# A change to a kernel

A Trainium2 kernel in raw Bass. Each change is traced through the code before it is run; then its result is given, and at the end why.

## The inputs

From the reference program:

~~~python
D_MODEL = 1024
BATCH = 1
SEQ = 512
DEPTH = 2
N_MIXERS = 2
N_A_LAYERS = (DEPTH + 1) // 2
N_B_LAYERS = DEPTH // 2
GDN_HEADS = 8
GDN_DK = 128
GDN_DV = 128
GDN_CONV = 4
GDN_CHUNK = 64
GDN_HK = GDN_HEADS * GDN_DK
GDN_HV = GDN_HEADS * GDN_DV
GDN_IN = 2 * GDN_HK + 2 * GDN_HV + 2 * GDN_HEADS
GDN_CONV_CH = 2 * GDN_HK + GDN_HV
DSW_GROUPS = ((128, 1), (512, 4), (2048, 16))
DSW_N_GROUPS = len(DSW_GROUPS)
DSW_HEADS = 8
DSW_DH = 64
DSW_HG = DSW_HEADS * DSW_DH
DSW_IN = 3 * DSW_N_GROUPS * DSW_HG
REL_BUCKETS = 32
REL_MAX_DIST = 2048
REL_HEADS = DSW_N_GROUPS * DSW_HEADS
FFN_HIDDEN = -(-8 * D_MODEL // (3 * 256)) * 256
RMS_EPS = 1e-6
HEAD_DIM = 64
ROPE_THETA = 10000.0
NORM_EPS = 1e-6
NEG = -1e30
BRANCH_W = D_MODEL // 2
N_BRANCH = 4
NSA_HEADS = BRANCH_W // HEAD_DIM
NSA_KV = 2
NSA_R = NSA_HEADS // NSA_KV
CMP_LEN = 32
CMP_STRIDE = 16
CMP_HIDDEN = 256
SEL_LEN = 64
SEL_TOPK = 16
NSA_WINDOW = 512
SEL_Q_CHUNK = 32
FORCE_BONUS = 1e3
SWA_KV = 2
Q_BLOCK = 128
def setup_inputs(seed=0):
    out = dict(first_inputs(seed))
    for name, value in second_inputs(seed + 1).items():
        if name != "x":
            out[name + "_2"] = value
    return out
def setup_inputs(seed=0):
    import zlib
    import numpy as np
    out = dict(_drawn_inputs(seed))
    spreads = {}
    factors = {'norm_mix': 2.973,
     'gdn_out_norm': 4.472,
     'dsw_q_norm': 27.738,
     'dsw_k_norm': 21.986,
     'swa_sinks_2': 200.0,
     'conv_b_2': 200.0,
     'conv_ln_b_2': 200.0,
     'ffn_conv_b_2': 69.671,
     'norm_ffn': 6.61,
     'rel_bias': 3.225,
     'norm_mix_pre_2': 4.893,
     'norm_mix_post_2': 28.946,
     'norm_ffn_pre_2': 13.969,
     'norm_ffn_post_2': 28.574,
     'nsa_cmp_pos_2': 60.165,
     'conv_ln_g_2': 64.0,
     'pool_scale_2': 11.294,
     'nsa_cmp_w1_2': 2.726}
    for name, (base, spread) in spreads.items():
        noise = np.random.default_rng([zlib.crc32(name.encode()), seed]).standard_normal(out[name].shape)
        drawn = base * np.exp(spread * noise) if base else spread * noise
        out[name] = jnp.asarray(drawn.astype(out[name].dtype))
    for name, factor in factors.items():
        out[name] = (out[name] * factor).astype(out[name].dtype)
    return out
~~~

## The kernel

This version passes the check below. Parts that the changes do not touch are left out, as marked.

~~~python
import math
from contextlib import ExitStack, contextmanager
import numpy as np
import concourse.bass as bass
from concourse import mybir
from concourse.alu_op_type import AluOpType as ALU
F32 = mybir.dt.float32
ACT = mybir.ActivationFunctionType
LOG_AND_EXP, GELU, SILU = 6, 11, 18
NEG_TOP = -3.0e38
AX = mybir.AxisListType
ds = bass.ds
P = 128
S = 512
D = 1024
KT = D // P
# ... lines 17 to 27 left out
WG, WH, WD = 3, 8, 64
WHG = WH * WD
# ... lines 30 to 40 left out
SLOT = 4096
# ... lines 42 to 103 left out
class Links:
# ... lines 105 to 110 left out
class Core:
    def __init__(self, nc, ctx, ins, out):
        self.nc, self.ins, self.out = nc, ins, out
# ... lines 114 to 118 left out
        self.kept = nc.dram_tensor("residual", (P, KT, S), F32, kind="Internal").ap()
# ... lines 120 to 124 left out
        self.slots = [sb(f"weight_slot{i}", [P, SLOT]) for i in range(2)]
# ... lines 126 to 137 left out
        self.ps = ctx.enter_context(nc.psum_tensor("psum", [P, 8, 512], F32))
        self.places = {}
    def next_sems(self):
        return list(self.banks[1 - self.turn])
# ... lines 142 to 160 left out
def stream_weights(sp, c, steps, loads, loaded, done, first=0, ahead=0):
    with sp.Fori(0, (steps - ahead) // 2) as i:
        for s in range(2):
            sp.wait_ge(done, i * 2 + (first + ahead + s + 1))
            for dst, src in loads(i * 2 + (ahead + s), c.slots[s]):
                sp.dma_start(dst, src).then_inc(loaded[s], 16)
def multiply_steps(pe, c, steps, dmas, loaded, done, freed, tiles, kt, weights, moving, ready=None, ready_from=0,
                   first=0, landed=0):
    if not first:
        pe.sem_inc(done, 2)
    with pe.Fori(0, steps // 2) as i:
        for s in range(2):
            pe.wait_ge(loaded[s], i * (16 * dmas) + (landed + 16 * dmas))
            pe.wait_ge(freed, i * 2 + (first + s + 1))
            for t in range(tiles):
                for k in range(kt):
                    if ready is not None and t == 0 and s == 0:
                        pe.wait_ge(ready, ready_from + k + 1)
                    last = c.nc.tensor.matmul(c.ps[:, 4 * s + t, :], weights(c.slots[s], t, k),
                                              moving(k), start=(k == 0), stop=(k == kt - 1))
# ... lines 181 to 184 left out
def columns(w, n0, n):
    return w.rearrange("(k p) n -> p k n", p=P)[:, :, ds(n0, n)]
def set_up(c, ring, w_ab, resets, scalars):
    nc, ins = c.nc, c.ins
# ... lines 189 to 202 left out
    for layer in range(DEPTH):
        pos = ins["nsa_cmp_pos_2"]
        vectors(f"cmp_pos{layer}", (pos[layer, 0, :, :], pos[layer, 1, :, :]))
    loads, at = [], 0
# ... lines 207 to 223 left out
    with c.stage(x_rows=[P, TT, D]) as (block, sems, x_rows):
# ... lines 225 to 228 left out
        row, cond_rows = x_rows[:, 0, 0:512], c.slots[0][0:KT, 2 * D:2 * D + P]
# ... lines 230 to 234 left out
        def _(sp):
# ... lines 236 to 239 left out
            for n in range(0, ADA_FIRST, 2):
                ada.load(sp, ring, n)
# ... lines 242 to 245 left out
            for n in range(len(ring), ADA_FIRST + ADA_ROWS):
                sp.wait_ge(ada.multiplied, n - len(ring) + 1)
                ada.load(sp, ring, n)
# ... lines 249 to 275 left out
        def _(act):
# ... lines 277 to 282 left out
            act.dma_start(w_ab[:, :, :], columns(ins["gdn_w_in"][0, :, :], GCH + GHK, 2 * GH)).then_inc(c.rows_loaded, 16)
# ... lines 284 to 288 left out
            for n in range(1, ADA_FIRST, 2):
                ada.load(act, ring, n)
            for t in range(TT):
                act.wait_ge(x_loaded[t], 16)
                nc.scalar.activation(c.slots[0][:, 0:D], x_rows[:, t, :], ACT.Square,
# ... lines 294 to 299 left out
            for n in range(ADA_FIRST, len(ring)):
                ada.load(act, ring, n)
# ... lines 302 to 324 left out
class Modulation:
    WIDE, CENTRE = P // 2, P // 2 - 1
    def __init__(self, c, sems, rows=5, columns=7):
        self.c, self.rows, self.columns = c, rows, columns
        self.spaced, self.multiplied, self.kept, self.turned, self.biased = sems
        self.standing = c.slots[1][:, 3 * D:4 * D].rearrange("p (k n) -> p k n", k=KT)
# ... lines 331 to 335 left out
    def load(self, engine, ring, n):
        engine.dma_start(ring[n % len(ring)], columns(self.c.ins["w_ada"][n // ADA_TILES, :, :], n % ADA_TILES * 512, 512)
                         ).then_inc(self.c.ada_loaded[n % len(ring)], 16)
# ... lines 339 to 345 left out
    def keep(self, dve, n, row):
        dve.wait_ge(self.multiplied, n)
        self.c.nc.vector.tensor_copy(row, self.c.ps[:, self.rows, :]).then_inc(self.kept, 1)
    def turn(self, pe, n, row):
        c, nc = self.c, self.c.nc
        pe.wait_ge(self.kept, 1)
        for t in range(4):
            last = nc.tensor.matmul(c.ps[:, self.columns, t:4 * n:4], row[:, t * P:(t + 1) * P], c.halves_added[:, 0:n], start=True, stop=True)
        last.then_inc(self.turned, 1)
    def add_bias(self, dve, first, n):
        c, b = self.c, self.c.column("b_ada")
        dve.wait_ge(self.turned, 1)
        c.nc.vector.tensor_tensor(c.mod[:, 4 * first:4 * (first + n)], c.ps[:, self.columns, 0:4 * n],
                                  c.vec[:, b + 4 * first:b + 4 * (first + n)], ALU.add).then_inc(self.biased, 1)
        dve.wait_ge(self.biased, 1)
def vector_rows(c):
    return c.slots[1][:, 0:8 * P].rearrange("p (t n) -> p t n", t=8)
# ... lines 363 to 369 left out
class Norm:
    def __init__(self, c, sems, diagonal, gain, shift=None, bank=0):
# ... lines 372 to 379 left out
    def tensor(self, pe):
        c, nc = self.c, self.c.nc
        if self.diagonal is not None:
            pe.wait_ge(self.diagonal_ready, 1)
            nc.tensor.matmul(c.ps[:, self.bank, :], c.ones[:, :], self.diagonal[:, :], start=True, stop=True).then_inc(self.spread, 1)
# ... lines 385 to 397 left out
class RowStats:
# ... lines 399 to 411 left out
    def tensor(self, pe):
        c, nc = self.c, self.c.nc
        for j, part in enumerate(self.parts(pe)):
            last = nc.tensor.matmul(c.ps[:, self.bank, :], c.ones[:, :], part, start=(j == 0), stop=(j == 2))
        last.then_inc(self.spread, 1)
# ... lines 417 to 430 left out
    def begin(self, dve):
        dve.sem_inc(self.summed, 1)
# ... lines 433 to 440 left out
class ProjectOut:
    def __init__(self, c, load, kt, moving, loaded, done, freed, **before):
        self.c, self.load, self.kt, self.moving = c, load, kt, moving
        self.loaded, self.done, self.freed, self.before = loaded, done, freed, before
        self.first = before.get("first", 0)
    @staticmethod
    def tile(slot, kt):
        return slot[:, SLOT - kt * P:SLOT].rearrange("p (k n) -> p k n", k=kt)
    def sync(self, sp, ahead=0):
        stream_weights(sp, self.c, KT, lambda n, slot: [(self.tile(slot, self.kt), self.load(n))],
            self.loaded, self.done, self.first, ahead)
    def tensor(self, pe):
        multiply_steps(pe, self.c, KT, 1, self.loaded, self.done, self.freed, 1, self.kt,
                       lambda slot, t, k: self.tile(slot, self.kt)[:, k, :], self.moving, **self.before)
    def vector(self, dve, finish, stats):
        def tile(n, s):
            dve.wait_ge(self.done, n + (self.first + 3))
            finish(n, self.c.ps[:, 4 * s, :]).then_inc(self.freed, 1)
        stats.begin(dve)
        with dve.Fori(0, stats.LAST // 2) as i:
            for s in range(2):
                tile(i * 2 + s, s)
                stats.add_tile(dve, i * 2 + s, s)
        for s in range(2):
            tile(stats.LAST + s, s)
    def scalar(self, act, stats):
        load_table(self.c.nc, act, LOG_AND_EXP)
        for n in range(KT):
# ... lines 469 to 477 stand in the diff
        def _(pool):
            pool.sem_inc(next_cleared, 1)
        @block.sync
# ... lines 481 to 487 stand in the diff
            stats.tensor(pe)
            keep_busy(c, pe, BUSY_BANK, 2)
        @block.scalar
        def _(act):
            out.scalar(act, stats)
        @block.vector
        def _(dve):
            dve.sem_inc(out.freed, 2)
            out.vector(dve, finish, stats)
def add_gated(c, layer, part):
    g = modulation(c, layer, part)
    return lambda n, psum: c.nc.vector.scalar_tensor_tensor(
        c.x[:, ds(n, 1), :], psum, c.mod[:, ds(n + g, 1)], c.x[:, ds(n, 1), :], ALU.mult, ALU.add)
class SevenProducts:
# ... lines 502 to 513 left out
        self.loaded = sems[0:2]
        self.before = 0
        self.folded, self.half_done, self.done, self.combined, self.t_in, self.t_hidden, self.multiplied, self.link = sems[2:10]
# ... lines 517 to 519 left out
        at = {"b11": 0, "b21": 0, "b22": 1, "t3": 1}
# ... lines 521 to 526 left out
    def tile_in(c, s, g):
        return c.slots[s][:, g * D:(g + 1) * D].rearrange("p (k n) -> p k n", k=KT)
    def sync(self, sp, load_in, load_out, ahead=False):
        c = self.c
        skip = 1 if ahead else 0
        with sp.Fori(0, self.KH - skip) as i:
            for s in range(2):
                sp.wait_ge(self.done, i * 2 + (s + 1 + 2 * skip))
                for g in range(2):
                    sp.dma_start(self.tile_in(c, s, g), load_in(i * P + (s * self.KH + skip) * P, g)).then_inc(self.loaded[s], 16)
        with sp.Fori(0, self.PAIRS // 2) as i:
            for j in range(6):
                s, m = j % 2, j // 3
                k0, kc = self.CHUNKS[j % 3]
                sp.wait_ge(self.done, i * 6 + (FT + j + 1))
                for b in range(self.BLOCKS):
                    sp.dma_start(self.block(c.slots[s], b, kc).rearrange("p (k n) -> p k n", k=kc),
                                 load_out(i * (2 * P) + (m * P + (b // 2) * (self.PAIRS * P)), (b % 2) * self.KH + k0, kc)
                                 ).then_inc(self.loaded[s], 16)
# ... lines 546 to 549 left out
    def gpsimd(self, pool, whole=False, lead=False):
        c, nc = self.c, self.c.nc
        def fold(s, kc, before):
            b = lambda n: self.block(c.slots[s], n, kc)
# ... lines 554 to 561 left out
        if whole:
            pool.sem_inc(self.folded, 4 * self.WHOLE)
        if lead:
            pool.sem_inc(self.folded, 4)
# ... lines 566 to 578 left out
        c, nc, at = self.c, self.c.nc, slice(q * self.HALF, (q + 1) * self.HALF)
# ... lines 580 to 585 left out
    def whole_steps(self, pe, tail, ready):
# ... lines 587 to 602 left out
        for s in range(2):
# ... lines 604 to 606 left out
            pe.sem_inc(self.half_done, 1)
    def begin(self, pe):
        pe.sem_inc(self.done, 2)
    def lead_step(self, pe, ready):
# ... lines 611 to 618 left out
        pe.sem_inc(self.half_done, 1)
    def tensor(self, pe, ready, second_free=None, whole=False, lead=False):
        c, nc = self.c, self.c.nc
        late = whole or lead
        ORDER = ((self.P1, self.A11, "b11"), (self.P2, self.A12, "b21"), (self.P6, self.S2, "t2"), (self.P7, self.S3, "t3"),
                 (self.P4, self.A22, "t4"), (self.P5, self.S1, "t1"), (self.P3, self.S4, "b22"))
        def products(s, bank, hidden, k0, kc, begin, end, folds, first=False):
            for r, b, name in ORDER:
                if r == self.P6:
                    pe.wait_ge(self.folded, folds)
                if first and r in (self.P6, self.P7, self.P4):
                    pe.wait_ge(self.t_in, {self.P6: 2, self.P7: 4 if late else 3, self.P4: 3 if late else 4}[r])
                for k in range(kc):
                    if first and not late and r in (self.P1, self.P2):
                        pe.wait_ge(ready, k + 1 + (KT // 2) * (r == self.P2))
                    last = nc.tensor.matmul(c.ps[:, 4 * bank + r // 2, (r % 2) * self.HALF:(r % 2 + 1) * self.HALF],
                                            c.slots[s][:, b * 512 + k * P:b * 512 + (k + 1) * P],
                                            self.operand(hidden, name, k0 + k),
                                            start=(begin and k == 0 and (r % 2 == 0 or not hidden)), stop=(end and k == kc - 1 and (r % 2 == 1 or r == self.P4 or not hidden)))
                if r == self.P4 and end:
                    last.then_inc(self.half_done, 1)
            last.then_inc(self.done, 1)
        if not whole:
            self.begin(pe)
        if lead:
            self.lead_step(pe, ready)
            pe.wait_ge(self.loaded[1], self.landed_in(0))
            if second_free is not None:
                pe.wait_ge(second_free, 2)
            products(1, 1, False, 0, KT // 2, True, True, 8, first=True)
        with pe.Fori(int(late), self.KH) as i:
            for s in range(2):
                pe.wait_ge(self.loaded[s], self.landed_in(i))
                pe.wait_ge(self.combined, i * 8 + (4 * s + 4))
                if s == 1 and second_free is not None:
                    pe.wait_ge(second_free, 2)
                products(s, s, False, 0, KT // 2, True, True, i * 8 + (4 * s + 4), first=(s == 0))
        with pe.Fori(0, self.PAIRS // 2) as i:
            for j in range(6):
                m, part = j // 3, j % 3
                k0, kc = self.CHUNKS[part]
                pe.wait_ge(self.loaded[j % 2], self.landed_out(i, j))
                if part == 0:
                    pe.wait_ge(self.combined, i * 8 + (4 * FT + 4 * m + 4))
                pe.wait_ge(self.t_hidden, 4 * (k0 + kc))
                products(j % 2, m, True, k0, kc, part == 0, part == 2, i * 24 + (4 * FT + 4 * j + 4))
# ... lines 665 to 695 left out
    def whole_taken(self, dve):
        dve.sem_inc(self.combined, 4)
        dve.sem_inc(self.link, 4)
# ... lines 699 to 711 left out
    def combine(self, dve, n, bank, half, full, c1, c2):
# ... lines 713 to 722 left out
        else:
            dve.wait_ge(self.first_copied, n + 1)
            dve.sem_inc(self.link, 1)
# ... lines 726 to 741 left out
def first_ffn_weights(c, sp, layer):
    for s in range(2):
        for g in range(2):
            sp.dma_start(SevenProducts.tile_in(c, s, g), columns(c.ins["w_ffn_in"][layer, :, :], s * (FT // 2) * P + g * F1, P)
                         ).then_inc(c.next_sems()[(LOAD0, LOAD1)[s]], 16)
class LayerAhead:
# ... lines 748 to 750 left out
        self.c, self.layer, self.scratch = c, layer, scratch
# ... lines 752 to 787 left out
    def load_half(self, act, half, column):
        tile = columns(self.c.ins["w_ada"][self.layer, :, :], column, 512)
        act.dma_start(self.tile[:, half, :, :], tile[:, half * (KT // 2):(half + 1) * (KT // 2), :]).then_inc(self.half_loaded[half], 16)
    def scale_rows(self, dve, q, u, part):
        c, nc = self.c, self.c.nc
        to = self.scaled[:, ds(q, 1), :]
        if part == 0:
            dve.wait_ge(self.half_loaded[u], q * 16 + 16)
        for at in (2 * part, 2 * part + 1):
# ... lines 797 to 803 left out
        if part == 1:
            dve.wait_ge(self.link, q * KT + (4 * u + 4))
            dve.sem_inc(self.taken, 1)
# ... lines 807 to 816 left out
        at, b = 4 * ADA_TILES * self.layer, c.column("b_ada") + 4 * ADA_TILES * self.layer
# ... lines 818 to 821 left out
def swiglu(c, layer, ahead=None):
    nc = c.nc
    w_in, w_out = c.ins["w_ffn_in"][layer, :, :], c.ins["w_ffn_out"][layer, :, :]
    with c.nc.sbuf_tensor(f"ffn_hidden{layer}", [P, FT, S], F32) as hidden:
        with c.stage(gate=[P, 2, S], up=[P, 2, S], total=[P, S], square=[P, 2, S], sums_in=[P, 3, KT // 2, S // 2],
# ... lines 827 to 836 left out
            def _(sp):
                ffn.sync(sp, lambda n0, g: columns(w_in, n0 + g * F1, P), lambda n0, k0, kc: columns(w_out, n0, P)[:, k0:k0 + kc, :],
# ... lines 839 to 900 left out
            def _(dve):
                dve.sem_inc(ffn.combined, 8)
# ... lines 903 to 905 left out
                def first_tile():
# ... lines 907 to 911 left out
                    dve.sem_inc(ffn.combined, 4)
                    dve.sem_inc(ffn.link, 4)
# ... lines 914 to 934 left out
                add = add_gated(c, layer, 5)
# ... lines 936 to 950 left out
def gdn_rows(c, layer, decay_rows, decay_cols, ring, w_ab, resets, scalars):
    nc = c.nc
    G, E, B = range(3)
    with c.stage(stacked=[P, S], work=[GH, 4, S], root=[P, S]) as (block, sems, stacked, work, root):
# ... lines 955 to 966 left out
        def _(sp):
            pair_weights(c, sp, 0, 0, c.first_head)
            sp.dma_start(c.kept, c.x[:, :, :]).then_inc(c.x_kept, 16)
# ... lines 970 to 1046 left out
def pair_weights(c, engine, n, pair, loaded):
    for g in range(2):
        engine.dma_start(SevenProducts.tile_in(c, pair, g),
                         columns(c.ins["gdn_w_in"][0, :, :], n * P + (2 * pair + g) * GHK, P)).then_inc(loaded, 16)
class HeadProducts(SevenProducts):
    def __init__(self, c, sems):
        self.c = c
        self.loaded = sems[0:2]
        self.folded, self.half_done, self.done, self.combined, self.t_in, self.link = sems[2:8]
        self.sums_in = c.x[:, 0:6, :].rearrange("p a s -> p (a s)").rearrange("p (j k n) -> p j k n", j=3, k=KT // 2)
        self.work = c.x[:, 6:8, :].rearrange("p a s -> p (a s)").rearrange("p (j n) -> p j n", j=4)
    def sync(self, sp):
        pair_weights(self.c, sp, 0, 1, self.loaded[1])
        with sp.Fori(0, GH - 1) as i:
            for pair in range(2):
                sp.wait_ge(self.done, i * 2 + (pair + 1))
                pair_weights(self.c, sp, i + 1, pair, self.loaded[pair])
    def fold(self, pool, n, pair):
        nc, b, at = self.c.nc, lambda j: self.block(self.c.slots[pair], j), n * 8 + 4 * pair
# ... lines 1066 to 1080 left out
    def multiply(self, pe, n, pair, which, first=False):
        c, nc, at = self.c, self.c.nc, n * 8 + 4 * pair
        OPERANDS = {self.P1: (self.A11, "b11"), self.P2: (self.A12, "b21"), self.P6: (self.S2, "t2"), self.P7: (self.S3, "t3"),
                    self.P4: (self.A22, "t4"), self.P5: (self.S1, "t1"), self.P3: (self.S4, "b22")}
        for r in which:
# ... lines 1086 to 1099 left out
            for k in range(KT // 2):
                last = nc.tensor.matmul(c.ps[:, r // 2, (r % 2) * self.HALF:(r % 2 + 1) * self.HALF],
                                        self.block(c.slots[pair], b)[:, k * P:(k + 1) * P], self.operand(False, name, k),
# ... lines 1103 to 1112 left out
        nc, p, at, step = self.c.nc, self.product, n * 8 + 4 * pair, n * 2 + pair
# ... lines 1114 to 1125 left out
        nc, p, at, step = self.c.nc, self.product, n * 8 + 4 * pair, n * 2 + pair
# ... lines 1127 to 1133 left out
def gdn_heads(c, st, decay_rows, decay_cols):
    nc = c.nc
    G, E, B = range(3)
    with c.stage(two_qkv=[P, 2, 3, S], root=[P, 2, S], picks=[BETA_ROWS.stop, 2, P], hot=[BETA_ROWS.stop, GH], chunkmask=[P, P]) as (
# ... lines 1138 to 1141 left out
        (consts, freed, filtered, convolved, silued, squared, summed, rooted, normed,
# ... lines 1143 to 1160 left out
        def _(pe):
            def head(n, s, follow):
# ... lines 1163 to 1168 left out
                pe.wait_ge(freed, n + 2)
# ... lines 1170 to 1215 left out
        def _(act):
            cw = c.column("gdn_conv")
            act.wait_ge(consts, 48)
            def filter_tile(n, s, t):
                if t == 0:
                    act.wait_ge(freed, n + 1)
# ... lines 1222 to 1237 left out
            def head(n, s, follow):
                qkv = two_qkv[:, s, :, :]
                act.wait_ge(freed, n + 2)
# ... lines 1241 to 1266 left out
        def _(dve):
            cw = c.column("gdn_conv")
            dve.sem_inc(freed, 2)
# ... lines 1270 to 1285 left out
            def head(n, s, follow):
# ... lines 1287 to 1330 left out
                nc.vector.tensor_tensor(far[:, :, 0:HC], made[HC:P, :, HC:P], decay[HC:P, :, HC:P], ALU.mult).then_inc(freed, 1)
# ... lines 1332 to 1343 left out
def gdn_core(c, layer, st, tu, uu):
# ... lines 1345 to 1347 left out
    with c.stage(levels=[P, LEVELS, HC], masked=[P, 2, S], pairs=[P, 2, S], inner=[P, 2, S], scaled=[P, ADA_LATE, S],
# ... lines 1349 to 1377 left out
        def _(sp):
            sp.dma_start(levels[:, :, :], c.const("levels").rearrange("p (l n) -> p l n", l=LEVELS)).then_inc(consts, 16)
            sp.dma_start(c.x[:, :, :], c.kept).then_inc(x_back, 16)
# ... lines 1381 to 1393 left out
        def _(pool):
# ... lines 1395 to 1405 left out
            pool.sem_inc(next_cleared, 1)
# ... lines 1407 to 1419 left out
            for k in range(KT):
# ... lines 1421 to 1428 left out
                if at == KT // 2 - 1:
                    pool.wait_ge(pool_link, 2 * k + 1)
                    pool.wait_ge(taken, 2 * POOL_ROW + half)
                    pool.sem_inc(taken, 1)
        @block.tensor
        def _(pe):
            pe.sem_inc(out.done, 2)
# ... lines 1436 to 1577 left out
            with pe.Fori(0, KT // 2) as i:
                for s in range(2):
                    pe.wait_ge(out.loaded[s], i * 16 + 16)
                    pe.wait_ge(out.freed, i * 2 + (s + 1))
                    for k in range(GH):
                        if s == 0 and k % HALF == 0:
                            pe.wait_ge(gated, 2 * NCH - 1 + k // HALF)
                        last = nc.tensor.matmul(c.ps[:, 4 * s, :], out.tile(c.slots[s], GH)[:, k, :], og[:, k, :],
# ... lines 1586 to 1644 left out
        def _(dve):
            dve.sem_inc(out.freed, 2)
# ... lines 1647 to 1659 left out
            def scale_row(i, k):
# ... lines 1661 to 1669 left out
                if at == KT // 2 - 1:
                    dve.wait_ge(ada_link, i * KT + (k + 1))
                    dve.sem_inc(taken, 1)
# ... lines 1673 to 1732 left out
            out.vector(dve, add_gated(c, layer, 2), stats_of_x)
def gated_deltanet(c, layer):
    nc = c.nc
    with ExitStack() as ctx:
# ... lines 1737 to 1748 left out
        gdn_core(c, layer, st, c.slots[0][:, :].rearrange("p (h a n) -> p h a n", h=GH, a=2), c.h[:, :, :])
# ... lines 1750 to 1755 left out
def window_part(c, engine, m, part, loaded):
    g, n, w = m // (WH // 2), m % (WH // 2), c.ins["dsw_w_in"][0, :, :]
    engine.dma_start(c.slots[m % 2][:, part * D:(part + 1) * D].rearrange("p (k n) -> p k n", k=KT),
                     columns(w, n * P + (part * WG + g) * WHG, P)).then_inc(loaded, 16)
class WindowProducts(SevenProducts):
# ... lines 1761 to 1772 left out
        at = 4 * max(g - 1, 0)
# ... lines 1774 to 1779 left out
    def fold_early(self, pool, m):
        nc, b, at = self.c.nc, lambda j: self.block(self.c.slots[m % 2], j), 4 * (m - 1)
# ... lines 1782 to 1785 left out
    def fold_late(self, pool, m):
        nc, b, at = self.c.nc, lambda j: self.block(self.c.slots[m % 2], j), 4 * (m - 1)
# ... lines 1788 to 1793 left out
    def moving(self, m, name, k):
        if name[0] == "t":
            return self.sums_in[:, int(name[1]) - 1, k, :]
        far, half = name in ("b21", "b22"), name == "b22"
        return self.h_of[m // (WH // 2)][:, k + far * (KT // 2), half * self.HALF:(half + 1) * self.HALF]
    def multiply(self, pe, m, which):
        c, nc, at, g = self.c, self.c.nc, 4 * (m - 1), m // (WH // 2)
        OPERANDS = {self.P1: (self.A11, "b11"), self.P2: (self.A12, "b21"), self.P6: (self.S2, "t2"), self.P7: (self.S3, "t3"),
                    self.P4: (self.A22, "t4"), self.P5: (self.S1, "t1"), self.P3: (self.S4, "b22")}
        for r in which:
# ... lines 1804 to 1816 left out
            for k in range(KT // 2):
                last = nc.tensor.matmul(self.product(r), self.block(c.slots[m % 2], b)[:, k * P:(k + 1) * P],
                                        self.moving(m, name, k), start=(k == 0), stop=(k == KT // 2 - 1))
            if r in (self.P1, self.P7, self.P5, self.P3):
                last.then_inc({self.P1: self.first_done, self.P7: self.half_done, self.P5: self.late_done, self.P3: self.done}[r], 1)
    def combine_early(self, dve, m, kept):
        nc, p, at = self.c.nc, self.product, 4 * (m - 1)
# ... lines 1824 to 1827 left out
        dve.wait_ge(kept, 2 * m)
# ... lines 1829 to 1833 left out
        nc, p, at = self.c.nc, self.product, 4 * (m - 1)
# ... lines 1835 to 1849 left out
def window_attention(c, layer, scratch, biases, o_groups, neg_max, sums, tile):
# ... lines 1851 to 1853 left out
    with c.stage(square=[P, 2, S], root=[P, 2, 8], key_root=[P, S], q_two=[P, 2, S], k_two=[P, 2, S], v_rows=[P, 2, TT, P],
# ... lines 1855 to 1859 left out
        (w0, w1, projected, v_projected, squared, kept, summed, key_logged, logged, key_rooted, rooted, normed,
# ... lines 1861 to 1897 left out
        def _(sp):
            def load_half(j, half):
                if j:
                    sp.wait_ge(taken, 2 * (j - 1) + half + 1)
                w = columns(c.ins["w_ada"][1, :, :], (ADA_FIRST + j) * 512, 512)
                sp.dma_start(tile[:, half, :, :], w[:, half * (KT // 2):(half + 1) * (KT // 2), :]).then_inc(half_loaded[half], 16)
            sp.dma_start(c.kept, c.x[:, :, :]).then_inc(c.x_kept, 16)
# ... lines 1905 to 1929 left out
        def _(pe):
            def weights(m, part, k):
                return c.slots[m % 2][:, (part * KT + k) * P:(part * KT + k + 1) * P]
# ... lines 1933 to 1949 left out
            def first_product(m):
# ... lines 1951 to 1953 left out
                if m == 1:
                    pe.wait_ge(squared, 2)
                    pe.wait_ge(kept, 2)
# ... lines 1957 to 1988 left out
            def scores(r):
                m = r // TT
                b, first, nk = keys(r)
                if b == 0:
                    pe.wait_ge(normed, m + 1)
                    pe.wait_ge(kept, 2 * m + 2)
# ... lines 1995 to 2067 left out
        def _(act):
            def keep(m, part):
# ... lines 2070 to 2080 left out
                nc.scalar.activation((k_two, q_two)[part][:, m % 2, :], of, ACT.Copy).then_inc(kept, 1)
# ... lines 2082 to 2142 left out
        def _(dve):
# ... lines 2144 to 2146 left out
            def normalise(m):
                dve.wait_ge(key_rooted, m + 1)
                dve.wait_ge(kept, 2 * m + 1)
# ... lines 2150 to 2169 left out
            def scale_part(r):
# ... lines 2171 to 2185 left out
                if b % 2:
                    dve.sem_inc(taken, 1)
                if b == 3:
                    dve.sem_inc(ada_summed, 1)
# ... lines 2190 to 2195 left out
            seven.combine_early(dve, 1, kept)
            seven.combine_late(dve, 1)
            dve.wait_ge(biases_loaded, 16 * 4 * (P // COPIES))
            for r in range(NR):
# ... lines 2200 to 2208 left out
                if b == 2 and m + 2 < LAST:
                    seven.combine_early(dve, m + 2, kept)
# ... lines 2211 to 2222 left out
def window_combine(c, o_groups, neg_max, sums, o):
    nc = c.nc
    WO = 8 * P
    with c.stage(order=[P, WO + 8], mine=[P, 2, TT, 2, WH, TT], weights=[P, WG, TT, WH], top=[P, TT, WH], total=[P, TT, WH],
                 wide=[P, 2, WG, TT, 2, 64], part=[P, 3, S]) as (block, sems, order, mine, weights, top, total, wide, part):
        (consts, masked, ordered, dve_link, differed, exped, weighed, widened, spread, scaled, added, pool_added, next_cleared, x_back) = sems[:14]
        SPREAD, NB = 2, 6
        by_pair = weights[:, :, :, :].rearrange("p g b (j a) -> p j g b a", a=2)
        @block.sync
        def _(sp):
# ... lines 2233 to 2239 stand in the diff
            pool.sem_inc(next_cleared, 1)
            for pair in range(4):
                pool.wait_ge(added, pair + 1)
                nc.gpsimd.tensor_tensor(o[:, pair, :], o[:, pair, :], part[:, 1 + pair % 2, :], ALU.add).then_inc(pool_added, 1)
            pool.wait_ge(pool_added, 4)
        @block.tensor
        def _(pe):
            keep_busy(c, pe, BUSY_BANK, 3)
# ... lines 2248 to 2278 left out
        def _(dve):
# ... lines 2280 to 2307 left out
            for pair in range(4):
                for g in range(WG):
                    n = pair * WG + g
                    dve.wait_ge(spread, n + 1)
                    if g == 2 and pair >= 2:
                        dve.wait_ge(pool_added, pair - 1)
                    to = (o[:, pair, :], part[:, 0, :], part[:, 1 + pair % 2, :])[g]
                    nc.vector.tensor_tensor(to, o_groups[:, g * 4 + pair, :], c.ps[:, SPREAD + n % NB, :], ALU.mult).then_inc(scaled, 1)
                dve.wait_ge(scaled, WG * pair + WG)
                nc.vector.tensor_tensor(o[:, pair, :], o[:, pair, :], part[:, 0, :], ALU.add).then_inc(added, 1)
# ... lines 2318 to 2326 stand in the diff
        sb = lambda name, shape: ctx.enter_context(nc.sbuf_tensor(name, shape, F32))
        o_groups, o = sb("o_groups", [P, WG * 4, S]), sb("o_windows", [P, 4, S])
        neg_max, sums = sb("neg_max", [P, WG * 32]), sb("sums", [P, WG * 32])
# ... lines 2330 to 2336 stand in the diff
    at = c.column(name)
    return lambda k: c.vec[:, ds(layer * KT + (at + k), 1)]
Q_A, KV_A, GATE_A, Q_D, KV_D, IN_B, IN_C = 0, 512, 1280, 1304, 1816, 2072, 3096
def compressed_weights(c):
    return [slot[:, 3 * D:4 * D].rearrange("p (k n) -> p k n", k=KT) for slot in c.slots]
GROUPS = 2
QA0, QA1, KS, KW, VSW, KD, VD, QD0, QD1 = range(9)
NT = 9
STEPS = ((QA0, QA1), (KS, KW), (VSW, KD, VD), (QD0, QD1))
# ... lines 2346 to 2352 left out
def attend_step(c, engine, layer, g, j, tiles, halves, wide, loaded):
    for i, t in enumerate(tiles):
        i = PLACE.get(t, i)
        tile = c.slots[j % 2][:, i * D:(i + 1) * D].rearrange("p (k n) -> p k n", k=KT)
# ... lines 2357 to 2362 left out
def first_attend_weights(c, sp, layer, done):
    sems = c.next_sems()
# ... lines 2365 to 2370 left out
class AttendProducts(SevenProducts):
# ... lines 2372 to 2387 left out
    def fold_early(self, pool, q, slot):
        nc, b, at = self.c.nc, lambda j: self.block(self.c.slots[slot], j), 4 * q
# ... lines 2390 to 2393 left out
    def fold_late(self, pool, q, slot):
        nc, b, at = self.c.nc, lambda j: self.block(self.c.slots[slot], j), 4 * q
# ... lines 2396 to 2400 left out
    def moving(self, name, k):
        if name[0] == "t":
            return self.sums_in[:, int(name[1]) - 1, k, :]
        far, half = name in ("b21", "b22"), name == "b22"
        return self.c.h[:, k + far * (KT // 2), half * self.HALF:(half + 1) * self.HALF]
    def multiply(self, pe, q, slot, far_free):
        c, nc, at = self.c, self.c.nc, 4 * q
# ... lines 2408 to 2411 left out
        for r, b, name in ORDER:
# ... lines 2413 to 2418 left out
            for k in range(KT // 2):
                last = nc.tensor.matmul(self.product(r), self.block(c.slots[slot], b)[:, k * P:(k + 1) * P], self.moving(name, k),
# ... lines 2421 to 2427 left out
        nc, p, at = self.c.nc, self.product, 4 * q
# ... lines 2429 to 2444 left out
def attend(c, layer, gates, w1, o_nsa, o_swa, sums_in):
# ... lines 2446 to 2468 left out
        at = br * 8 + g * 4
# ... lines 2470 to 2475 left out
    with c.stage(w2=[P, 2, 2, 64], rope=[P, 2, S], band=[P, 2 * P], causal=[P, S],
# ... lines 2477 to 2492 left out
        loaded = (w0_loaded, w1_loaded)
        seven = AttendProducts(c, sems[52:58], sums_in, work, raw)
        kc_weights = compressed_weights(c)
        after = c.next_sems()
# ... lines 2497 to 2503 left out
        def _(sp):
            def load(g, j):
                sp.wait_ge(projected, g * 4 + (j + 1))
                attend_step(c, sp, layer, g, j, STEPS[j], HALVES, WIDE, loaded[j % 2])
# ... lines 2508 to 2524 left out
            load(0, 1)
# ... lines 2526 to 2531 left out
            for g in range(GROUPS):
                for j in range(4):
                    if j < 2:
                        load(g, j + 2)
                    elif g + 1 < GROUPS:
                        load(g + 1, j - 2)
# ... lines 2538 to 2576 left out
        def _(pe):
            pe.sem_inc(projected, 2)
            pe.sem_inc(turned, RING)
            pe.sem_inc(attended, 2)
            n = GROUPS * NCMP
            def project(g, j, tiles=None):
# ... lines 2583 to 2588 left out
                for t in STEPS[j] if tiles is None else tiles:
# ... lines 2590 to 2595 left out
                    for k in range(KT):
                        last = nc.tensor.matmul(c.ps[:, BANK_OF[t], :], c.slots[j % 2][:, (i * KT + k) * P:(i * KT + k + 1) * P],
# ... lines 2598 to 2745 left out
        def _(act):
# ... lines 2747 to 2759 left out
            act.sem_inc(turned_copied, RING)
            act.sem_inc(o_copied, 1)
# ... lines 2762 to 2834 left out
        def _(dve):
# ... lines 2836 to 2854 left out
            for g in range(GROUPS):
# ... lines 2856 to 2876 left out
                for t in range(NR + 1):
                    if t in (1, 4, 5):
                        rotate({1: 4, 4: 5, 5: 6}[t])
                    if g == GROUPS - 1 and t == 13:
                        dve.sem_inc(ahead.t_in, 4)
# ... lines 2882 to 2944 left out
class SevenSteps(SevenProducts):
    def __init__(self, c, sems, loaded, done, sums_in, work):
        self.c, self.loaded, self.done, self.sums_in, self.work = c, loaded, done, sums_in, work
# ... lines 2948 to 2970 left out
        to, a, b = of[n]
        nc.vector.tensor_tensor(to, a, b, ALU.subtract).then_inc(self.t_in, 1)
    def fold(self, pool, n):
        nc = self.c.nc
        b = lambda j: self.block(self.c.slots[n % 2], j)
# ... lines 2976 to 2984 left out
    def multiply(self, pe, n):
# ... lines 2986 to 2992 left out
        for r, b, name in ORDER:
# ... lines 2994 to 2997 left out
            for k in range(KT // 2):
                last = nc.tensor.matmul(c.ps[:, 4 * s + r // 2, (r % 2) * self.HALF:(r % 2 + 1) * self.HALF],
                                        c.slots[s][:, b * 512 + k * P:b * 512 + (k + 1) * P], self.operand(name, k),
# ... lines 3001 to 3010 left out
def first_conv_weights(c, sp, layer, done, before):
    for s in range(2):
        sp.wait_ge(done, before + s)
        for t in range(2):
            sp.dma_start(c.slots[s][:, t * D:(t + 1) * D].rearrange("p (k n) -> p k n", k=KT),
                         layer_columns(c.ins["w_in_2"], layer, s * P + IN_B + t * BW, P)).then_inc(c.next_sems()[(LOAD0, LOAD1)[s]], 16)
def conv_pool_gates(c, layer, o_conv, o_pool, gates, sums_in, early):
# ... lines 3018 to 3022 left out
    with c.stage(padded=[P, CT, PAD + S], windows=[P, 2, PPAD + S], poolinv=[P, 64],
# ... lines 3024 to 3030 left out
        loaded = (load0, load1)
        seven = SevenSteps(c, sems[CONV_SUMS], loaded, done, sums_in, work)
        seven.first_done, seven.first_copied = sems[27:29]
        ahead = BranchProducts(c, c.next_sems(), early, None)
        @block.gpsimd
        def _(pool):
# ... lines 3037 to 3064 left out
            pool.sem_inc(pooled, 1)
# ... lines 3066 to 3075 left out
            def tile(s, t):
                return c.slots[s][:, t * D:(t + 1) * D].rearrange("p (k n) -> p k n", k=KT)
# ... lines 3078 to 3094 left out
        def _(pe):
# ... lines 3096 to 3107 left out
            pe.sem_inc(done, 2)
# ... lines 3109 to 3214 left out
class AddNormed:
# ... lines 3216 to 3219 left out
    def __init__(self, c, sems, out, gain, square, total, diagonal, next_norm=True):
# ... lines 3221 to 3230 left out
    def scalar(self, act):
        c, nc, out = self.c, self.c.nc, self.out
        self.warm_root(act)
        for n in range(KT - 1):
            y = c.ps[:, 4 * (n % 2), :]
            act.wait_ge(out.done, n + out.first + 3)
            nc.scalar.activation(c.h[:, n, :], y, ACT.Copy, scale=self.gain(n)).then_inc(self.kept, 1)
            act.wait_ge(self.summed, n + 1)
            nc.scalar.activation(self.square[:, n % 2, self.YY, :], y, ACT.Square).then_inc(out.freed, 1)
            act.wait_ge(out.freed, n + out.first + 3)
            act.wait_ge(self.kept, n + 1)
# ... lines 3242 to 3246 left out
        nc.scalar.activation(c.h[:, n, :], c.ps[:, 4 * s, :], ACT.Copy, scale=self.gain(n)).then_inc(self.kept, 1)
        act.wait_ge(self.kept, n + 1)
# ... lines 3249 to 3263 left out
    def tensor(self, pe):
        c, nc = self.c, self.c.nc
        late = self.late_tiles()
        pe.wait_ge(self.summed, KT - len(late) + 2)
        self.sum_up(self.YY, self.YY_BANK, 0, self.total, True, False)
        for i, s in enumerate(late):
            pe.wait_ge(self.late_squared, self.late_from + i + 1)
            last = self.sum_up(self.YY, self.YY_BANK, 0, self.square[:, s, :, :], False, i == len(late) - 1)
        last.then_inc(self.turned, 1)
        if self.next_norm:
            self.sum_up(self.XZ, self.Z_BANK, 0, self.total, True, False)
            self.sum_up(self.ZZ, self.Z_BANK, TT, self.total, False, False)
        pe.wait_ge(self.diagonal_ready, 1)
        nc.tensor.matmul(c.ps[:, self.SPREAD, :], c.ones[:, :], self.diagonal[:, :], start=True, stop=True).then_inc(self.spread, 1)
        if self.next_norm:
            pe.wait_ge(self.crossed, KT)
            pe.wait_ge(self.squared, KT)
            for i, s in enumerate(late):
                self.sum_up(self.XZ, self.Z_BANK, 0, self.square[:, s, :, :], False, False)
                last = self.sum_up(self.ZZ, self.Z_BANK, TT, self.square[:, s, :, :], False, i == len(late) - 1)
            last.then_inc(self.z_summed, 1)
            keep_busy(c, pe, NORM_BANK, 3)
            pe.wait_ge(self.next_ready, 1)
            nc.tensor.matmul(c.ps[:, NORM_BANK, :], c.ones[:, :], self.total[:, 0, :], start=True, stop=True)
    def begin(self, dve):
        dve.sem_inc(self.summed, 1)
        self.c.nc.vector.memset(self.total[:, self.kinds, :], 0.0).then_inc(self.summed, 1)
    def cross_tile(self, dve, n, s, k):
        c, nc = self.c, self.c.nc
        if self.next_norm:
            dve.wait_ge(self.kept, n + 1)
# ... lines 3295 to 3312 left out
    def finish_vector(self, dve):
# ... lines 3314 to 3323 left out
        dve.wait_ge(self.kept, KT)
# ... lines 3325 to 3351 left out
class HalfTail:
# ... lines 3353 to 3361 left out
        self.tokens, self.columns = slice(q * self.HS, (q + 1) * self.HS), slice(q * self.TQ, (q + 1) * self.TQ)
# ... lines 3363 to 3392 left out
    def next_root(self, act):
        c = self.c
        act.wait_ge(self.link, 5)
        c.nc.scalar.activation(self.small(4), c.energy[:, self.columns], ACT.Sqrt, bias=c.eps[:, :], scale=1.0 / D).then_inc(self.rooted, 1)
# ... lines 3397 to 3405 left out
    def next_invert(self, dve):
        c = self.c
        dve.wait_ge(self.rooted, 2)
        c.nc.vector.reciprocal(c.rstd[:, self.columns], self.small(4)).then_inc(self.inverted, 1)
        dve.wait_ge(self.inverted, 2)
        self.put(self.next_diagonal, c.rstd[:, self.columns]).then_inc(self.next_ready, 1)
# ... lines 3412 to 3483 left out
class BranchProducts(SevenSteps):
# ... lines 3485 to 3489 left out
        self.loaded = (sems[LOAD0], sems[LOAD1]) + tuple(sems[30:32])
        self.folded, self.half_done, self.done, self.combined, self.link, self.first_done, self.first_copied = sems[32:39]
# ... lines 3492 to 3494 left out
        at = (1 - m % 2) * (SLOT // 2)
# ... lines 3496 to 3498 left out
    def load(self, sp, layer, n):
        i, b = n // len(BRANCHES), BRANCHES[n % len(BRANCHES)]
        w = self.c.ins["w_branch_2"].rearrange("l b (k p) n -> p l b k n", p=P)
        for g in range(2):
            at = (i + g * (KT // 2)) * P
            sp.dma_start(self.buffer(n)[:, g * BW:(g + 1) * BW].rearrange("p (k n) -> p k n", n=P),
                         w[:, ds(layer, 1), b, :, ds(at, P)].rearrange("p l k n -> p (l k) n")).then_inc(self.loaded[n % self.BUFFERS], 16)
# ... lines 3506 to 3533 left out
        at = {"b11": b11, "t3": t3, "b21": b21, "b22": b22}
# ... lines 3535 to 3563 left out
    at = (2 * D if n < KT // 2 else 0) + n % 2 * D
    return c.slots[n // 2 % 2][:, at:at + D].rearrange("p (k n) -> p k n", k=KT)
def merge_branches(c, layer, operands, gates, late_room):
# ... lines 3567 to 3570 left out
    with c.stage(square=[P, 2, 3, HS], total=[P, 3, HS], diagonal=[P, 2, HS], work=[P, 3, HS], made=[P, 2, 2, S]) as (
            block, sems, square, total, diagonal, work, made):
        done, freed, gated = sems[2:5]
        kept, taken, squared, crossed, summed, next_cleared, added = sems[6:13]
# ... lines 3575 to 3590 left out
        def _(pool):
            pool.sem_inc(next_cleared, 1)
# ... lines 3593 to 3611 left out
        def _(act):
# ... lines 3613 to 3615 left out
            def keep(j):
                act.wait_ge(done, 2 + KT + j + 1)
                nc.scalar.activation(half(c.h, j), y(j), ACT.Copy, scale=post(ORDER[j][1])).then_inc(kept, 1)
# ... lines 3619 to 3621 left out
                act.wait_ge(kept, j + 1)
# ... lines 3623 to 3631 left out
        def _(sp):
# ... lines 3633 to 3641 left out
            for s in range(2):
                sp.wait_ge(done, 2 + 2 * KT + 2 * s + 2)
                for g in range(2):
                    sp.dma_start(SevenProducts.tile_in(c, s, g), layer_columns(c.ins["ffn_w_up_2"], layer, s * (FT // 2) * P + g * F2, P)
                                 ).then_inc(c.next_sems()[(LOAD0, LOAD1)[s]], 16)
        @block.tensor
        def _(pe):
            pe.sem_inc(done, 2 + KT)
            for n in range(STEPS):
                seven.multiply(pe, n)
            def product(j, ks):
                q, n = ORDER[j]
                for k in ks:
                    if j < 2:
# ... lines 3656 to 3658 left out
                        else:
                            pe.wait_ge(freed, k // (KT // 2) + 1)
# ... lines 3661 to 3685 left out
        def _(dve):
# ... lines 3687 to 3697 left out
            for g in range(2):
                sum_ = gates[:, KT // 2 - 1 + g * (KT // 2), :]
                dve.wait_ge(gated, 2 * STEPS - 1 + g)
                nc.vector.tensor_tensor(sum_, sum_, made[:, (STEPS - 1) % 2, g, :], ALU.add).then_inc(freed, 1)
            def add_tile(j):
                q, s = ORDER[j][0], j % 2
                dve.wait_ge(kept, j + 1)
# ... lines 3705 to 3727 left out
class AddNormedPairs(AddNormed):
# ... lines 3729 to 3731 left out
    def scalar(self, act):
# ... lines 3733 to 3736 left out
        def keep(t, k, n):
            nc.scalar.activation(c.h[:, k, :], c.h[:, k, :], ACT.Copy, scale=self.gain(k)).then_inc(self.kept, 1)
            if self.next_norm:
                act.wait_ge(self.kept, n + 1)
                nc.scalar.activation(self.square[:, t, self.ZZ, :], c.h[:, k, :], ACT.Square).then_inc(self.squared, 1)
            else:
                act.sem_inc(self.squared, 1)
# ... lines 3744 to 3778 left out
class FinalPairs(AddNormedPairs):
# ... lines 3780 to 3803 left out
    def tensor(self, pe):
        late, ahead = self.late_tiles(), len(self.X_BANKS)
        pe.wait_ge(self.summed, KT - len(late) + 2)
        self.sum_up(self.YY, self.YY_BANK, 0, self.total, True, False)
        for b in range(ahead):
            self.turn_x(pe, b)
        for i, s in enumerate(late):
            pe.wait_ge(self.late_squared, self.late_from + i + 1)
            last = self.sum_up(self.YY, self.YY_BANK, 0, self.square[:, s, :, :], False, i == len(late) - 1)
        last.then_inc(self.turned, 1)
        pe.wait_ge(self.kept, KT)
        pe.wait_ge(self.out.combined, 4 * FT + 4 * self.out.PAIRS + 8)
        for b in range(self.HALVES):
            self.turn_z(pe, b)
            if b + ahead < self.HALVES:
                self.turn_x(pe, b + ahead)
# ... lines 3820 to 3845 left out
def conv_ffn(c, layer, late_room, sums_in):
    nc = c.nc
    w_up, w_down = c.ins["ffn_w_up_2"], c.ins["ffn_w_down_2"]
    with c.nc.sbuf_tensor(f"conv_ffn_hidden{layer}", [P, FT, S], F32) as hidden:
        with c.stage(raw=[P, 2, 2, S], u=[P, 2, 2, S], square=[P, 2, 3, S], total=[P, 3, S], root=[P, S],
# ... lines 3851 to 3904 left out
            def _(dve):
                dve.sem_inc(ffn.combined, 8)
                dve.sem_inc(ffn.multiplied, 2)
# ... lines 3908 to 3941 left out
    for layer in range(DEPTH):
# ... lines 3943 to 3979 left out
    ins = {k[3:]: nc.dram_tensor(k, a.shape, F32, kind="ExternalInput").ap() for k, a in arrays.items()}
# ... lines 3981 to 3983 left out
~~~

## The check

Each version is built for the chip and then run in the instruction-level simulator with its race detector on. The run must end, and the outputs must be finite and agree with the reference within bounds. A version can fail by a data race, a semaphore race, a deadlock, NaN or inf, wrong values, a read of memory that it has not written, or a refusal by the build. The simulator fills memory that was never written with NaN and refuses most reads of bytes that still belong to an earlier tile. The race detector takes semaphore waits and drains, with what follows from them, as order. Queue order serves between TensorE's matmuls and transposes, except in the row-tile case below; on another engine it does not order a compute instruction's write after an earlier compute instruction's read, whatever the distance. It also counts as data races, when nothing orders them, two engines on one PSUM bank and 32-partition quadrant, reads included; two matmuls from different row tiles of one tiling mode into one bank and quadrant; and two Pool instructions in which different Q7 cores both read or both write the same 16 partitions, the cores being counted from each operand's start partition. A wait on an engine's compute instruction covers its earlier compute instructions. Most reads of SBUF or PSUM bytes last written under another tensor's name are refused, padding included.

## Change 1, to the kernel above

~~~diff
--- before.py
+++ after.py
@@ -469,9 +469,9 @@
             act.wait_ge(self.freed, self.first + n + 3)
             stats.square_tile(act, n, n % 2, self.c.x[:, n, :])
         stats.root(act)
-def project_out(c, layer, w, kt, moving, finish):
+def project_out(c, layer, kt, moving, finish):
     with c.stage(square=[P, 2, S], total=[P, S]) as (block, sems, square, total):
-        out = ProjectOut(c, lambda n: columns(w, n * P, P), kt, moving, sems[0:2], sems[2], sems[3])
+        out = ProjectKept(c, None, kt, moving, sems[0:2], sems[2], sems[3])
         stats = RowStats(c, sems[4:8], square, total, FFN_BANK)
         next_cleared = sems[8]
         @block.gpsimd
@@ -481,7 +481,6 @@
         def _(sp):
             sp.wait_ge(next_cleared, 1)
             first_ffn_weights(c, sp, layer)
-            out.sync(sp, 2)
         @block.tensor
         def _(pe):
             out.tensor(pe)
@@ -2233,7 +2232,7 @@
             sp.dma_start(order[:, :], c.const("order")).then_inc(consts, 16)
             sp.dma_start(c.x[:, :, :], c.kept).then_inc(x_back, 16)
             sp.wait_ge(next_cleared, 1)
-            first_out_weights(c, sp)
+            ProjectKept(c, lambda n: out_weights(c, n), WHG // P, None, None, None, None).load_all(sp, c.next_sems()[0:2])
             sp.wait_ge(x_back, 16)
         @block.gpsimd
         def _(pool):
@@ -2318,9 +2317,22 @@
                 dve.wait_ge(added, pair + 1)
 def out_weights(c, n):
     return columns(c.ins["dsw_w_out"][0, :, :], n * P, P)
-def first_out_weights(c, sp):
-    for n in range(2):
-        sp.dma_start(ProjectOut.tile(c.slots[n], WHG // P), out_weights(c, n)).then_inc(c.next_sems()[n], 16)
+class ProjectKept(ProjectOut):
+    def kept(self, n):
+        at = SLOT - (n // 2 + 1) * self.kt * P
+        return self.c.slots[n % 2][:, at:at + self.kt * P].rearrange("p (k n) -> p k n", k=self.kt)
+    def load_all(self, sp, loaded):
+        for n in range(KT):
+            sp.dma_start(self.kept(n), self.load(n)).then_inc(loaded[n % 2], 16)
+    def tensor(self, pe):
+        pe.sem_inc(self.done, 2)
+        for n in range(KT):
+            pe.wait_ge(self.loaded[n % 2], 16 * (n // 2 + 1))
+            pe.wait_ge(self.freed, n + 1)
+            for k in range(self.kt):
+                last = self.c.nc.tensor.matmul(self.c.ps[:, 4 * (n % 2), :], self.kept(n)[:, k, :], self.moving(k),
+                                               start=(k == 0), stop=(k == self.kt - 1))
+            last.then_inc(self.done, 1)
 def dilated_attention(c, layer, ahead, scratch):
     nc = c.nc
     with ExitStack() as ctx:
@@ -2330,7 +2342,7 @@
         with nc.sbuf_tensor("biases", [P, WH, 4, P], F32) as biases:
             window_attention(c, layer, scratch, biases, o_groups, neg_max, sums, ahead.rearrange("p (h k) n -> p h k n", h=2))
         window_combine(c, o_groups, neg_max, sums, o)
-        project_out(c, layer, c.ins["dsw_w_out"][0, :, :], WHG // P, lambda k: o[:, k, :], add_gated(c, layer, 2))
+        project_out(c, layer, WHG // P, lambda k: o[:, k, :], add_gated(c, layer, 2))
 def layer_columns(w, layer, n0, n):
     return w.rearrange("l (k p) n -> p l k n", p=P)[:, ds(layer, 1), :, ds(n0, n)].rearrange("p l k n -> p (l k) n")
 def layer_gain(c, name, layer):
~~~

### Trace

1. The hunks in order.
- `project_out` loses parameter `w` and builds `ProjectKept(c, None, kt, moving, sems[0:2], sems[2], sems[3])`.
- Its sync body loses `out.sync(sp, 2)`. This touches both weight slots, `loaded`, and the sync engine's waits on `done`.
- `window_combine` replaces two weight loads with `load_all` on `c.next_sems()[0:2]`: eight DMAs into both slots.
- `first_out_weights` goes. `ProjectKept` arrives with `kept`, `load_all` and its own `tensor`, touching PSUM banks 0 and 4, `done`, `freed` and `loaded`.
- The call in `dilated_attention` drops the weight argument.

2. Names and arguments. The constructor is `(c, load, kt, moving, loaded, done, freed, **before)`. The call in `window_combine` gives `c`, a lambda, `WHG // P`, and four `None` values: seven arguments, which match. `load_all` uses only `kept`, `load` and its own `loaded` argument. The call in `project_out` gives `load=None`, and with `out.sync` removed nothing there calls `self.load`. The class is defined below `project_out`, but the name is looked up at call time. With no `before`, `self.first` is 0. This closes.

3. Addresses. `WHG = 8 * 64 = 512`, so `kt = 4` and one tile is 512 columns of F32. `at = SLOT - (n // 2 + 1) * 512` gives, in slot n % 2:
- n = 0, 1: 3584 to 4096
- n = 2, 3: 3072 to 3584
- n = 4, 5: 2560 to 3072
- n = 6, 7: 2048 to 2560

The eight tiles are disjoint and in bounds. Source `columns(..., n * P, P)` has shape [128, 4, 128], equal to the destination view. n = 7 covers columns 896 to 1024 of D.

4. Can the FFN preload overwrite a kept tile? `first_ffn_weights` writes `tile_in(c, s, g)`, `g * D:(g + 1) * D`, so columns 0 to 2048 of each slot. The lowest kept column is 2048. The half-open slice closes the question, for all g and s. Its increments go to the next bank's load semaphores, not to this stage's `sems[0:2]`.

5. Do the added writes at 2048 to 3584 meet older users of the slots? `window_part` fills parts of width D in `window_attention`, including columns 2048 to 3072. Those products belong to the preceding stage, and the printed body of `window_combine` touches no slot outside its loads. What `c.stage` does at its boundary is left out, as is the memory behind `scratch`, so nothing is charged here.

6. Tensor against vector. The new code starts with `pe.sem_inc(self.done, 2)` and adds one per tile, so tile n makes `done` equal n + 3. `ProjectOut.vector` waits `n + (self.first + 3)`: 3 at n = 0, 6 at n = 3, 10 at n = 7. These match.
`freed` begins at 2 through `dve.sem_inc(out.freed, 2)`. The tensor engine waits `n + 1`: n = 0 and 1 need 1 and 2, met at once. n = 2 needs 3, so tile 0 must have been consumed before bank 0 is reused. n = 7 needs 8, which is the consumption of tile 5, the previous user of bank 4. `scalar` waits `freed` at n + 3, unchanged. No cycle appears.

7. PSUM and matmul legality. Each group is four matmuls into one 512-column bank, `start` at k = 0 and `stop` at k = 3. Banks are 0 and 4 alternately, as `4 * (n % 2)`, and `vector` reads `4 * s` with the same parity. Stationary [128, 128] and moving [128, 512] are the former shapes. The `o` operand is unchanged.

8. Waits removed with `out.sync(sp, 2)`. In `stream_weights`, with `ahead = 2`, i = 0, s = 0 waited `done` at 3 before loading tile 2 into slot 0. That wait means tile 0's matmuls had finished, and they had themselves waited for tile 0's weights at 16. So one DMA at most was outstanding on each `loaded[s]`, and thresholds 16, 32, 48, 64 each named one transfer. Is that property kept?

9. The new issue order in `load_all` has no wait inside:
`sp.dma_start(self.kept(n), self.load(n)).then_inc(loaded[n % 2], 16)`.
On `loaded[0]`, tiles 0, 2, 4, 6 are issued back to back; on `loaded[1]`, tiles 1, 3, 5, 7. Final values are 64 and 64. The consumer is
`pe.wait_ge(self.loaded[n % 2], 16 * (n // 2 + 1))`.
First trip, n = 0: threshold 16 on `loaded[0]`. Four transfers can each supply it, wholly or in parts. Middle trip, n = 4: threshold 48, with three of four transfers needed and no rule for which. Last trips, n = 6 and 7: threshold 64, the full sum, which is sound. So the waits for n = 0 to 5 do not identify their transfers.

10. Does the queue give the order? All eight are issued from SP. The Trainium skill's DMA page says that completion is not FIFO per issuing engine, and that with two DMAs in flight on one semaphore, a wait meant for the first can pass on the later one's early engine increments. It asks for one semaphore per in-flight slot. Issue order therefore does not close the question.

11. Does anything make the transfers complete before the tensor engine waits? After `load_all` the sync engine does `sp.wait_ge(x_back, 16)`. That semaphore belongs only to the load of `c.x`, issued earlier; it says nothing of the eight weight loads. No printed line in `window_combine` waits on `next_sems()[0:2]`. The former two loads crossed the same stage boundary, each alone on its semaphore, and were waited for at 16 in the next stage. `next_cleared` is before `load_all`, so it orders the clear ahead of the increments but does not order increments among themselves. Whether the omitted stage exit drains DMA is not printed, but the semaphores of the next bank exist to carry completions across it.

12. Comparison with legitimate shared increments. `first_ffn_weights` puts two DMAs on one semaphore, and `landed_in` is not printed. In `gdn_heads`, `act.wait_ge(consts, 48)` is a threshold over several transfers. The printed `biases_loaded` wait also carries a multiplied-out count. `x_loaded[t]` uses one semaphore per transfer where each is consumed separately. The new intermediate thresholds are different: individual tiles are taken from a partial sum.

13. Consequence. The wait at 16 can be met by different increments, so the read of `kept(0)` is also not firmly ordered after its own write. The ambiguous wait comes before that matmul in the tensor program, so the semaphore fault is met first, with the data race as its consequence. It does not depend on a lucky timing: the four increments are unordered on every schedule.

14. Weighing. Addresses, bank reuse, counts of `done` and `freed`, and arguments close. The remaining fault is the partial-sum wait on `loaded[0]` and `loaded[1]` with four ungated DMAs each. The forecast is a semaphore race at the first tile's wait; a pass would need completion order that no printed line provides.

Verdict before the run: it fails with a semaphore race (chance of passing: 12 in 100).

### Result

The version failed with a semaphore race.

~~~text
SemaphoreRace: PE (I-9792) waits for semaphore $112 bank0_0 >= 16, which can be met by SP (I-9571) (incremented it to 16) and also by SP (I-9577) (incremented it to 64): on hardware the wait may pass after either.
~~~

## Trying a fix

Step 9 found it: `bank0_0` is `loaded[0]`, PE I-9792 is tile 0's wait at 16, and SP I-9571 and I-9577 reach 16 and 64 among four unordered transfers. Only the full 64 identifies them, so every tile's wait must ask for that, on both semaphores.

~~~diff
--- before.py
+++ after.py
@@ -2328,5 +2328,5 @@
         pe.sem_inc(self.done, 2)
         for n in range(KT):
-            pe.wait_ge(self.loaded[n % 2], 16 * (n // 2 + 1))
+            pe.wait_ge(self.loaded[n % 2], 16 * (KT // 2))
             pe.wait_ge(self.freed, n + 1)
             for k in range(self.kt):
~~~

Each semaphore receives four increments of 16, so a wait at 64 counts all of them and no other order can satisfy it; all eight loads stay ahead of the stage. The count is reachable, as nothing in `load_all` waits on the tensor engine. The remaining risk is a second fault that this one hid: the wider writes at columns 2048 to 3584 could meet a left-out user of the slots. That seems unlikely. Chance of passing: 86 in 100.

The patched version passed the check.

The run confirms that waiting for 64 on both semaphores removes the race and ends within bounds; the patched version was not run on a chip. All eight early loads remain. The patch cures the fault but adds more order than needed: tile 0 now also waits for tiles 2, 4 and 6. "every tile's wait must ask for that" is too strong: one semaphore per tile would serve with each wait at 16.

## Why change 1 failed

For a wait for at least a count of DMA increments, an increment it does not count is safe only when ordered after the wait or after the increments that it counted. The Trainium skill's DMA page adds that completion is not FIFO per issuing engine. The removed `done` waits had supplied that order. On a chip the failing version could multiply with weights not fully landed (not run).

The trace in hindsight. Steps 8 to 10 decided it and hold: the removed `done` waits had kept one transfer outstanding per semaphore, and issue order does not replace them. Step 11 rested on a left-out stage exit and said so; the failure shows that whatever stands there did not make the wait safe. The data race that step 13 adds as a consequence is not in the message. In the patched version each matmul group waits for all four transfers on its semaphore, its own tile's included.

To carry over. When a change prefetches several tiles at once and drops the waits that spaced their DMAs, check every threshold below the total on a shared semaphore. Each increment that such a threshold does not count must be ordered after the wait or after the increments that it counted. Where that order is missing, a semaphore for each tile, a wait for the full total, or waits that order the transfers will serve.
